# A change to a kernel

A Trainium2 kernel in raw Bass. Each change is traced through the code before it is run; then its result is given, and at the end why.

## The inputs

From the reference program:

~~~python
D_MODEL = 2048
BATCH = 1
SEQ = 256
DEPTH = 2
N_MIXERS = 2
GRID_W = 64
NORM_EPS = 1e-6
MLSTM_HEADS = 4
MLSTM_V_DIM = D_MODEL // MLSTM_HEADS
MLSTM_QK_DIM = MLSTM_V_DIM // 2
MLSTM_CHUNK = 128
MLSTM_F_BIAS_LO = 3.0
MLSTM_F_BIAS_HI = 6.0
MLSTM_IN = 2 * MLSTM_HEADS * MLSTM_QK_DIM + 2 * MLSTM_HEADS * MLSTM_V_DIM + 4 * MLSTM_HEADS
ATTN_HEAD_DIM = 128
ATTN_Q_HEADS = D_MODEL // ATTN_HEAD_DIM
ATTN_KV_HEADS = 4
ATTN_GROUPS = ATTN_Q_HEADS // ATTN_KV_HEADS
ATTN_Q_BLOCK = 128
ROPE_THETA = 10000.0
ATTN_IN = (ATTN_Q_HEADS + 2 * ATTN_KV_HEADS) * ATTN_HEAD_DIM
PEER_HEADS = 8
PEER_N_KEYS = 128
PEER_EXPERTS = PEER_N_KEYS ** 2
PEER_TOPK = 16
PEER_QUERY_DIM = 256
PEER_HALF = PEER_QUERY_DIM // 2
PEER_TOKEN_BLOCK = 128
PEER_V_SCALE = PEER_HEADS ** -0.5
kernel_name = "hybrid_mlstm_axialgqa_peer_encoder"
_drawn_inputs = setup_inputs
def setup_inputs(seed: int = 0) -> dict:
    key = jax.random.key(seed)
    ks = jax.random.split(key, 17)
    n_a = (DEPTH + N_MIXERS - 1) // N_MIXERS
    n_b = DEPTH // N_MIXERS
    f32 = jnp.float32
    nrm = lambda k, shape, scale: jax.random.normal(k, shape, f32) * scale
    gain = lambda k, shape: 1.0 + 0.05 * jax.random.normal(k, shape, f32)
    nq = ATTN_Q_HEADS * ATTN_HEAD_DIM
    f_bias = jnp.linspace(MLSTM_F_BIAS_LO, MLSTM_F_BIAS_HI, MLSTM_HEADS, dtype=f32)
    base = jnp.array([0.0, 1.0, 0.0, 1.0], f32)[:, None] * f_bias[None, :]
    return {
        'x': nrm(ks[0], (BATCH, SEQ, D_MODEL), 1.0),
        'ln_mix': gain(ks[1], (DEPTH, D_MODEL)),
        'ln_ffn': gain(ks[2], (DEPTH, D_MODEL)),
        'mlstm_w_in': nrm(ks[3], (n_a, D_MODEL, MLSTM_IN), D_MODEL ** -0.5),
        'mlstm_gate_bias': base[None] + nrm(ks[4], (n_a, 4, MLSTM_HEADS), 0.1),
        'mlstm_head_norm': gain(ks[5], (n_a, MLSTM_HEADS, MLSTM_V_DIM)),
        'mlstm_w_out': nrm(ks[6], (n_a, MLSTM_HEADS * MLSTM_V_DIM, D_MODEL), (MLSTM_HEADS * MLSTM_V_DIM) ** -0.5),
        'attn_w_in': nrm(ks[7], (n_b, D_MODEL, ATTN_IN), D_MODEL ** -0.5),
        'attn_q_norm': gain(ks[8], (n_b, ATTN_HEAD_DIM)),
        'attn_k_norm': gain(ks[9], (n_b, ATTN_HEAD_DIM)),
        'attn_w_out': nrm(ks[10], (n_b, nq, D_MODEL), nq ** -0.5),
        'peer_wq': nrm(ks[11], (DEPTH, D_MODEL, PEER_HEADS * PEER_QUERY_DIM), D_MODEL ** -0.5),
        'peer_k1': nrm(ks[12], (DEPTH, PEER_N_KEYS, PEER_HALF), PEER_HALF ** -0.5),
        'peer_k2': nrm(ks[13], (DEPTH, PEER_N_KEYS, PEER_HALF), PEER_HALF ** -0.5),
        'peer_u': nrm(ks[14], (DEPTH, PEER_EXPERTS, D_MODEL), D_MODEL ** -0.5),
        'peer_v': nrm(ks[15], (DEPTH, PEER_EXPERTS, D_MODEL), PEER_V_SCALE),
    }
def setup_inputs(seed=0):
    import zlib
    import numpy as np
    out = dict(_drawn_inputs(seed))
    spreads = {}
    factors = {'attn_q_norm': 4.857, 'attn_k_norm': 4.643}
    for name, (base, spread) in spreads.items():
        noise = np.random.default_rng([zlib.crc32(name.encode()), seed]).standard_normal(out[name].shape)
        drawn = base * np.exp(spread * noise) if base else spread * noise
        out[name] = __import__('jax').numpy.asarray(drawn.astype(out[name].dtype))
    for name, factor in factors.items():
        out[name] = (out[name] * factor).astype(out[name].dtype)
    return out
~~~

## The kernel

This version passes the check below. Parts that the changes do not touch are left out, as marked.

~~~python
import concourse.bass as bass
from concourse import mybir
from contextlib import ExitStack
import numpy as np
F32 = mybir.dt.float32
F32R = mybir.dt.float32r
U32 = mybir.dt.uint32
ALU = mybir.AluOpType
ACT = mybir.ActivationFunctionType
AX = mybir.AxisListType
P = 128
GRID_W = 64
# ... lines 13 to 53 left out
class Steps:
    def __init__(self, eng, sem):
        self.eng, self.sem, self.n, self.loop = eng, sem, 0, 0
    def did(self, ins):
        self.n += 1
        ins.then_inc(self.sem, 1)
        return self.loop + self.n
    def need(self, count):
        self.eng.wait_ge(self.sem, count)
def trunk_kernel(nc, consts, x, ln_mix, ln_ffn, m_w_in, m_gate_bias, m_head_norm, m_w_out,
                 a_w_in, a_q_norm, a_k_norm, a_w_out, wq, k1T, k2T, uv_tab, out):
    D = x.shape[-1]
    KT = D // P
    NB = x.shape[1] // P
# ... lines 68 to 74 left out
    HEADS = wq.shape[1]
    TOPK = 16
    CH = 512
    QK = KT // 4
    SLOT = QK * CH
    NUV = NDIAG = 6
    RING = 2 * NUV
    UNITS = NB * HEADS
    assert SLOT == D and NB == 2 and T == 256 and M_V == CH and DH == P
    with ExitStack() as ctx:
# ... lines 85 to 92 left out
        def sem(name):
            return ctx.enter_context(nc.semaphore(name))
        const = sb("const", C_KEPT)
        shared = sb("shared", 3072)
        x_sb = sb("x_sb", NB * D)
        actT_sb = sb_placed("actT_sb", KT * T)
        ring_sb = sb_placed("ring_sb", RING * SLOT)
        arena = sb("arena", 3 * NB * D)
        gain = sb("gain", D)
# ... lines 102 to 105 left out
        qkgain = sb("qkgain", 2 * P)
        ident = const[:, C_ID:C_ID + P]
        tri = [shared[:, M_TRI + d * P:M_TRI + (d + 1) * P] for d in range(2)]
        ones = shared[:, M_ONES:M_ONES + P]
        iota = const[:, C_IOTA:C_IOTA + 16]
# ... lines 111 to 118 stand in the diff
        w_gate_hi, w_gate_lo = (w_gate_parts[:, i * KT * 16:(i + 1) * KT * 16] for i in range(2))
        gatesT = ring[10][0:16, 0:T]
        xn = [arena[:, b * D:(b + 1) * D] for b in range(NB)]
        yT = arena[:, 2 * D:4 * D].rearrange("p (k t) -> p k t", t=T)
# ... lines 123 to 126 left out
        banks = [ctx.enter_context(nc.psum_tensor(f"bank{i}", [P, CH], F32)) for i in range(8)]
        acc, trb, mis = banks[0:4], banks[4:6], banks[6:8]
        consts_in, shared_in, gain_in = sem("consts_in"), sem("shared_in"), sem("gain_in")
        x_in = [sem("x_in0"), sem("x_in1")]
        keys_in, wg_in, qkg_in = sem("keys_in"), sem("wg_in"), sem("qkg_in")
        dve_done, act_done = sem("dve_done"), sem("act_done")
        ssq_ready, ms_ready, rstd_ready, xn_ready = sem("ssq_ready"), sem("ms_ready"), sem("rstd_ready"), sem("xn_ready")
        tr_full = [sem("tr_full_act"), sem("tr_full_dve")]
        tr_out = [sem("tr_out_act"), sem("tr_out_dve")]
        tr_hi = sem("tr_hi")
        w_landed = [sem(f"w_landed{j}") for j in range(4)]
        w_hi = sem("w_hi")
        w_lo = [sem(f"w_lo{j}") for j in range(4)]
        w_used = sem("w_used")
        first_full = sem("first_full")
        acc_out = sem("acc_out")
        y_ready, ssq4_ready = sem("y_ready"), sem("ssq4_ready")
        wg_hi, wg_lo, gT_full, gT_ready = sem("wg_hi"), sem("wg_lo"), sem("gT_full"), sem("gT_ready")
        gates_full, exp_in, exp_out, ls_ready, cum_full = (sem(n) for n in ("gates_full", "exp_in", "exp_out", "ls_ready", "cum_full"))
        a_ready, bc_full, bc_used = sem("a_ready"), sem("bc_full"), sem("bc_used")
        negm_ready, en_ready, decay_ready = sem("negm_ready"), sem("en_ready"), sem("decay_ready")
        s_full, s_used, p_ready = sem("s_full"), sem("s_used"), sem("p_ready")
        h_full, h_out, msh_ready, rh_ready, h_ready = (sem(n) for n in ("h_full", "h_out", "msh_ready", "rh_ready", "h_ready"))
        sq_ready, msq_ready, rq_ready, qk_ready = (sem(n) for n in ("sq_ready", "msq_ready", "rq_ready", "qk_ready"))
        as_full, amax_ready, ap_ready, an_ready, o_full, o_hi, o_out = (sem(n) for n in ("as_full", "amax_ready", "ap_ready", "an_ready", "o_full", "o_hi", "o_out"))
        wq_landed = [sem("wq_landed0"), sem("wq_landed1")]
        wq0_landed = [sem("wq0_landed0"), sem("wq0_landed1")]
        rq_full, rq_out, sc_full, sc_out = (sem(n) for n in ("rq_full", "rq_out", "sc_full", "sc_out"))
# ... lines 155 to 161 stand in the diff
        mproj = arena[:, :].rearrange("p (b n) -> p b n", b=NB)
        m_v = mproj[:, :, 2 * NQK:2 * NQK + NV]
        m_o = mproj[:, :, 2 * NQK + NV:2 * NQK + 2 * NV]
        m_h = mproj[:, :, 0:NV]
        m_qkT = ring_sb[:, 10 * SLOT:12 * SLOT].rearrange("p (k t) -> p k t", t=T)
# ... lines 167 to 174 left out
        h_junk = ring[10][:, 0:CH]
        a_k = arena[:, 0:1024].rearrange("p (b n) -> p b n", b=NB)
        a_v = arena[:, 1024:2048].rearrange("p (b n) -> p b n", b=NB)
        a_q = [arena[:, 2048 + i * 1024:3072 + i * 1024].rearrange("p (b n) -> p b n", b=NB) for i in range(2)]
        a_sq = arena[:, 4096:5120]
        a_t1 = arena[:, 5120:6144].rearrange("p (b h d) -> p b h d", b=NB, d=DH)
        a_t2 = arena[:, 6144:7168].rearrange("p (b h d) -> p b h d", b=NB, d=DH)
        a_qT = arena[:, 7168:11264].rearrange("p (k t) -> p k t", t=T)
        a_gcos, a_gsin = ([[shared[:, m * 512 + (2 * i + b) * P:m * 512 + (2 * i + b + 1) * P] for b in range(NB)]
                           for i in range(2)] for m in range(2))
        a_kT = ring[10][:, 0:A_KV * T].rearrange("p (k t) -> p k t", t=T)
        a_P = [ring[11][:, i * 512:(i + 1) * 512].rearrange("p (b s) -> p b s", b=NB) for i in range(2)]
        a_PT = [ring[11][:, 1024 + i * 512:1024 + (i + 1) * 512].rearrange("p (s t) -> p s t", s=NB) for i in range(2)]
# ... lines 188 to 212 left out
        LAYER_TILES = UNITS * TOPK
# ... lines 214 to 220 left out
        GR = {}
# ... lines 222 to 235 left out
        def wait_groups(eng, first, n):
            for par in range(2):
                last = max((g for g in range(first, first + n) if g % 2 == par), default=None)
                if last is not None:
                    eng.wait_ge(tr_out[par], last // 2 + 1)
        def copy_group(eng, copy, g, dst, cols=512, rows=P):
            eng.wait_ge(tr_full[g % 2], g // 2 + 1)
            src = trb[g % 2][0:rows, 0:cols]
            if len(dst.shape) == 3:
                src = src.rearrange("p (k t) -> p k t", t=dst.shape[2])
            copy(dst, src).then_inc(tr_out[g % 2], 1)
# ... lines 247 to 249 left out
        def y_group(l, c, b):
            return GR[f"n{2 * l + 1}"] + 2 * c + b
        def copy_y(eng, copy, l, c, b):
            copy_group(eng, copy, y_group(l, c, b), yT[:, 4 * c:4 * c + 4, b * P:(b + 1) * P])
        assert all(y_group(l, 0, 0) % 2 for l in range(2))
        SPLIT = {name: 8 * i for i, name in enumerate(("n0", "h", "n2"))}
        def hi_groups(act, copy, name, groups):
            for g in groups:
                at = GR[name] + g
                act.wait_ge(tr_full[at % 2], at // 2 + 1)
                copy(norm_dst(g, actT_hi), trb[at % 2][:, :].rearrange("p (k t) -> p k t", t=P)).then_inc(tr_hi, 1)
        def lo_groups(dve, name, groups):
            for g in groups:
                at = GR[name] + g
# ... lines 264 to 277 stand in the diff
            return (5, 7, 9) if u < HEADS else (2, 4, 6)
        def queries_at(u):
            return {7 + 2 * i: (u + 2, i) for i in range(4)} if u + 2 < HEADS else {}
        def scored_head(u):
            return u + 1 if 0 < u < HEADS - 1 else None
        QUERY_COPY_AT, SCORES_AT, SCORES_COPY_AT = 0, 1, 3
        W_CH = {"m_in": (0, 12), "m_out": (12, 4), "a_in": (16, 6), "a_out": (22, 4)}
        M_CHUNKS = 16
        ALL_CHUNKS = 26
        waits_passed = {"pool": sem("pool_waits_passed"), "dve": sem("dve_waits_passed")}
        def settle(eng):
            eng.sem_inc(waits_passed["pool" if eng is pool_engine[0] else "dve"], 1)
        pool_engine = [None]
        block = ctx.enter_context(nc.Block())
        @block.sync
        def _(sp):
            sp.dma_start(xb[0], x[0, 0:P, :]).then_inc(x_in[0], 16)
# ... lines 295 to 307 stand in the diff
                    if l:
                        sp.wait_ge(sc_out, HEADS + 1)
                    sp.dma_start(keysT[:, i * P:(i + 1) * P], keys[i][l]).then_inc(keys_in, 16)
                rows = wq.rearrange("l h p n -> (l h p) n")
                def load(h, slots=wq_slot, landed=wq_landed):
                    for i in range(2):
                        sp.dma_start(slots[i].rearrange("p k n -> p (k n)"),
                                     rows[bass.ds(h * P + l * HEADS * P, P), i * SLOT:(i + 1) * SLOT]).then_inc(landed[i], 16)
                load(0, wq0_slot, wq0_landed)
                load(1)
                with sp.Fori(2, HEADS) as h:
# ... lines 319 to 326 stand in the diff
            load_chunks(m_w_in[0], *W_CH["m_in"], skip=1)
            load_chunks(m_w_out[0], *W_CH["m_out"])
            sp.wait_ge(h_ready, 8)
# ... lines 330 to 337 stand in the diff
            load_queries(1)
            sp.wait_ge(x_out, 4 * (NB + 1))
            sp.dma_start(out[0, 0:P, :], xb[0]).then_inc(stored, 16)
            for n in range(4):
                sp.wait_ge(x_out, 4 * (NB + 1) + n + 1)
                sp.dma_start(out[0, P:2 * P, n * CH:(n + 1) * CH], xb[1][:, n * CH:(n + 1) * CH]).then_inc(stored, 16)
            sp.wait_ge(stored, 16 * 5)
        @block.gpsimd
        def _(pool):
# ... lines 347 to 351 left out
            def norm(s, blocks=range(NB)):
                for b in blocks:
                    pool.wait_ge(ms_ready, 2 * s + b + 1)
                    rsqrt_of(rstd[:, b:b + 1], ms[:, b:b + 1], 1).then_inc(rstd_ready, 1)
            def gathers(l):
                quarters = 4 + 4 * (M_CHUNKS if l == 0 else ALL_CHUNKS)
                for u in range(UNITS):
                    gu, par = l * UNITS + u, u % 2
                    pool.wait_ge(idx_ready, gu + 1)
# ... lines 361 to 368 stand in the diff
                        pool.wait_ge(v_used, gu * TOPK + (k + 1))
                        at = slot_of(gu, k)
                        nc.gpsimd.indirect_dma_start(
                            out=uv_slot[at], out_offset=None, in_=uv_rows,
                            in_offset=bass.IndirectOffsetOnAxis(ap=idx_cur[par][:, k:k + 1], axis=0),
                        ).then_inc(uv_landed[at], 16)
            def lo_chunks(first, end):
                with pool.Fori(first, end) as c:
                    lo_weights(pool, nc.gpsimd, c, range(4))
            norm(0)
            lo_chunks(1, 13)
            for b in range(NB):
                pool.wait_ge(msh_ready, b + 1)
                rsqrt_of(h_r[:, 4 * b:4 * b + 4], h_ms[:, 4 * b:4 * b + 4], 4).then_inc(rh_ready, 1)
# ... lines 383 to 390 stand in the diff
            norm(3, [0])
            gathers(1)
        @block.scalar
        def _(act):
            st = Steps(act, act_done)
            copy = nc.scalar.copy
            act.sem_inc(acc_out, 4)
# ... lines 398 to 400 left out
            def square(s, b):
                if s == 0:
                    act.wait_ge(x_in[b], 16)
                else:
                    act.wait_ge(x_out, 4 * (NB * (s // 2 - 1) + b + 1))
                nc.scalar.activation(xn[b], xb[b], ACT.Square, accum_out=ssq[:, b:b + 1]).then_inc(ssq_ready, 1)
            def square_part(l, c, b):
# ... lines 408 to 411 left out
                nc.scalar.activation(sq_junk, xb[b][:, c * CH:(c + 1) * CH], ACT.Square,
                                     accum_out=ssq4[:, 4 * b + c:4 * b + c + 1]).then_inc(ssq4_ready, 1)
            def output_chunks(l, first):
# ... lines 415 to 425 left out
            def project_chunk(dst, pair, par, func=ACT.Copy):
                c = pair * 2 + par
                split_ahead(c)
                for b in range(NB):
                    if b == 0:
                        act.wait_ge(first_full, c + 1)
                    else:
                        act.wait_ge(w_used, c * 4 + 8)
                    nc.scalar.activation(dst[:, b, bass.ds(pair * (2 * CH) + par * CH, CH)],
                                         acc[2 * par + b][:, :], func).then_inc(acc_out, 1)
            def project(dst, c0, c1, func=ACT.Copy):
                with act.Fori(c0 // 2, c1 // 2) as pair:
                    for par in range(2):
                        project_chunk(dst, pair, par, func)
# ... lines 440 to 447 left out
            act.wait_ge(xn_ready, 2)
# ... lines 449 to 451 left out
            copy(w_gate_hi[:, :], w_gate[:, :]).then_inc(wg_hi, 1)
# ... lines 453 to 472 left out
            for i in range(8):
                act.wait_ge(h_full, i + 1)
                b, head = i // 4, i % 4
                nc.scalar.copy(m_h[:, b, head * M_V:(head + 1) * M_V], acc[i % 4][:, :]).then_inc(h_out, 1)
# ... lines 477 to 486 left out
            def peer(l):
                def router_query(h, blocks=slice(0, NB)):
                    n = h + (l * (HEADS + 1) + 1) if blocks != slice(0, 1) else l * (HEADS + 1)
                    lo, hi = blocks.start, blocks.stop
                    act.wait_ge(rq_full, n + 1)
                    q_t = [t.rearrange("p (s t) -> p s t", s=2)[:, :, lo * P:hi * P] for t in (q_T[:, :], mis[0][:, :])]
                    nc.scalar.copy(*q_t).then_inc(rq_out, 1)
                def router_scores(h, blocks=slice(0, NB)):
                    n = h + (l * (HEADS + 1) + 1) if blocks != slice(0, 1) else l * (HEADS + 1)
# ... lines 496 to 498 left out
                    for b in range(lo, hi):
                        dst = scur[:, :] if (h, hi) == (0, 1) else scores_bh[:, b, h * (2 * P):(h + 1) * (2 * P)]
                        last = nc.scalar.activation(dst, mis[1][:, b * 2 * P:(b + 1) * 2 * P], ACT.Copy,
                                                    scale=rstd[:, b:b + 1])
                    last.then_inc(sc_out, 1)
                def gate_exp(gu):
                    act.wait_ge(top_ready, gu + 1)
                    nc.scalar.activation(g_exp[:, :], c_top[:, :], ACT.Exp, bias=negmax[:, :],
                                         accum_out=g_sum[:, :]).then_inc(gexp_ready, 1)
                def unit(u):
                    gu = l * UNITS + u
                    head = scored_head(u)
                    for k in range(TOPK):
                        if k == choice_at(u)[1] + 1 and u < UNITS - 1:
                            gate_exp(gu + 1)
                        act.wait_ge(tanh_in, gu * TOPK + k + 1)
                        nc.scalar.activation(e_th[:, k:k + 1], e_in[:, k:k + 1], ACT.Tanh, scale=GELU_C).then_inc(tanh_out, 1)
                        act.wait_ge(w_ready, gu * TOPK + k + 1)
                        act.wait_ge(v_used, gu * TOPK + (k + 1))
                        nc.scalar.activation(diag[slot_of(gu, k)][:, :], ident, ACT.Copy,
                                             scale=e_w[:, k:k + 1]).then_inc(diag_ready, 1)
                        if head is not None and k == QUERY_COPY_AT:
# ... lines 521 to 526 stand in the diff
                            act.wait_ge(bank_done, 3 * (NB * l + b) + n + 1)
                        else:
                            act.wait_ge(v_used, NUV + (l * UNITS + (b + 1) * HEADS) * TOPK)
                        nc.scalar.copy(xb[b][:, n * CH:(n + 1) * CH], acc[n][:, :]).then_inc(x_out, 1)
                base = l * UNITS
                square_part(l, 3, 0)
                router_query(0, slice(0, 1))
                router_scores(0, slice(0, 1))
                copy_y(act, copy, l, 2, 1)
                gate_exp(base)
                square_part(l, 3, 1)
                copy_y(act, copy, l, 3, 1)
                router_query(0, slice(1, 2))
                router_scores(0, slice(1, 2))
# ... lines 541 to 544 left out
                    load_gain(3)
                for u in range(HEADS):
                    unit(u)
                results(0)
                if l == 0:
                    square(2, 0)
                for u in range(HEADS, UNITS):
# ... lines 552 to 563 stand in the diff
                if n:
                    act.wait_ge(msq_ready, n)
                for b in range(NB):
                    if b == 0:
                        act.wait_ge(first_full, c + 1)
                    else:
                        act.wait_ge(w_used, 4 + 4 * c + 4)
                    nc.scalar.activation(a_sq[:, b * CH:(b + 1) * CH], acc[2 * (c % 2) + b][:, :],
                                         ACT.Square).then_inc(sq_ready, 1)
            def copy_queries(c):
                for g in (2 * c, 2 * c + 1):
                    if aqT(g) % 2 == 0:
                        copy_group(act, copy, aqT(g), a_qT[:, 2 * g:2 * g + 2, :])
            hi_weights(act, 17, range(3))
            square_heads(16, 0)
            hi_weights(act, 17, [3])
            hi_weights(act, 18, range(2))
            for g in range(2):
                if (GR["akT"] + g) % 2 == 0:
                    copy_group(act, copy, GR["akT"] + g, a_kT[:, 2 * g:2 * g + 2, :])
            hi_weights(act, 18, [2])
            act.wait_ge(w_used, 4 + 4 * 17 + 4)
            for b in range(NB):
                nc.scalar.copy(a_v[:, b, :], acc[2 + b][:, :]).then_inc(acc_out, 1)
            hi_weights(act, 18, [3])
            hi_weights(act, 19, range(3))
# ... lines 590 to 596 left out
            for h in range(A_HEADS + 2):
# ... lines 598 to 610 left out
                if h >= 2:
                    act.wait_ge(o_full, h - 1)
                    nc.scalar.copy(actT_hi[:, h - 2, :], acc[(h - 2) % 4][:, 0:T]).then_inc(o_hi, 1)
                if h == 4:
                    copy_queries(3)
                    hi_weights(act, 22, [3])
            hi_weights(act, 23, range(3))
# ... lines 618 to 620 left out
        def _(pe):
            mm, tp = nc.tensor.matmul, nc.tensor.transpose
            pe.sem_inc(w_used, 4)
            pe.sem_inc(v_used, NUV)
            pe.wait_ge(consts_in, 16)
            def norm(s, name, b):
                pe.wait_ge(xn_ready, 2 * s + b + 1)
                transposes(name, xn[b], b)
            def transposed_group(name, src, g):
                at, q = GR[name] + g, g % 4
                wait_bank(pe, at)
                for i in range(4):
                    f = 4 * q + i
                    last = tp(trb[at % 2][:, i * P:(i + 1) * P], src[:, f * P:(f + 1) * P], ident)
                last.then_inc(tr_full[at % 2], 1)
            def transposes(name, src, b, ready=None):
                for g in range(4 * b, 4 * b + 4):
                    if ready is not None:
# ... lines 639 to 645 stand in the diff
                    if b == 0:
                        pe.wait_ge(w_lo[j], c + 1)
                    for k in range(QK):
                        x_hi, x_lo = (t[:, QK * j + k, b * P:(b + 1) * P] for t in (actT_hi, actT_lo))
                        w_hi_k, w_lo_k = (t[j][:, k * CH:(k + 1) * CH] for t in (w_hi_of, w_lo_of))
                        for i, (xp, wp) in enumerate(((x_hi, w_hi_k), (x_hi, w_lo_k), (x_lo, w_hi_k))):
                            last = mm(acc[2 * par + b][:, :], xp, wp, start=(j == 0 and k == 0 and i == 0),
                                      stop=(j == 3 and k == QK - 1 and i == 2), skip_group_check=True)
                    if b == 1:
                        last.then_inc(w_used, 1)
                    elif j == 3:
                        last.then_inc(first_full, 1)
                def by_quarters(c, par):
                    for j in range(4):
                        for b in range(NB):
                            quarter(c, par, b, j)
                        if after is not None:
                            after(c, j)
                def by_blocks(c):
                    for b, j in ((0, 0), (0, 1), (0, 2), (0, 3), (1, 0), (1, 1), (1, 2), (1, 3)):
                        quarter(c, c % 2, b, j)
                        within(b, j)
                if second is not None:
                    for b, j in ((0, 0), (0, 1), (1, 0), (1, 1), (0, 2), (1, 2), (0, 3), (1, 3)):
# ... lines 670 to 675 stand in the diff
                if after is not None:
                    for c in range(first, stop):
                        by_quarters(c, c % 2)
                elif first < stop:
                    with pe.Fori(first // 2, stop // 2) as pair:
                        for par in range(2):
                            by_quarters(pair * 2 + par, par)
                if within is not None:
                    by_quarters(end - 2, 0)
                    by_blocks(end - 1)
            ROUTER_PARTS = [(side, half) for side in range(2) for half in range(2)]
            def router(l, h, parts):
                for side, half in parts:
                    if side == 0:
                        pe.wait_ge(wq_landed[half], h * 16 + l * (HEADS - 1) * 16)
# ... lines 691 to 693 left out
                if parts[-1] == ROUTER_PARTS[-1]:
                    last.then_inc(rq_full, 1)
            def first_router(l, b, chunks):
# ... lines 697 to 704 left out
                if chunks[-1] == 3:
                    last.then_inc(rq_full, 1)
# ... lines 707 to 723 left out
            def y_behind(l, first):
                def after(c, j):
# ... lines 726 to 729 left out
            def last_chunk(l):
                def within(b, j):
# ... lines 732 to 769 left out
            for g in range(8):
                wait_bank(pe, GR["qk"] + g)
# ... lines 772 to 774 left out
                last.then_inc(tr_full[(GR["qk"] + g) % 2], 1)
            project(4, 6)
            pe.wait_ge(a_ready, 1)
            wait_bank(pe, GR["a"])
            for b in range(NB):
                last = tp(trb[GR["a"] % 2][0:8, b * P:(b + 1) * P], ga[:, b * 8:(b + 1) * 8], ident)
            last.then_inc(tr_full[GR["a"] % 2], 1)
            wait_groups(pe, GR["a"], 1)
# ... lines 783 to 788 left out
            wait_groups(pe, GR["qk"], 8)
# ... lines 790 to 800 left out
            for h in range(M_HEADS):
                wait_bank(pe, GR["pt"] + h)
# ... lines 803 to 806 left out
                last.then_inc(tr_full[(GR["pt"] + h) % 2], 1)
            pe.wait_ge(acc_out, 4 + 24)
            wait_groups(pe, GR["pt"], M_HEADS)
            for i in range(8):
# ... lines 811 to 814 left out
                for s in range(NB):
                    last = mm(acc[i % 4][:, :], m_PT[:, head, s, b * P:(b + 1) * P],
# ... lines 817 to 821 left out
            project(12, 16, second=lambda: transposes("h", m_h[:, 1], 1, h_ready), within=last_chunk(0),
                    after=y_behind(0, 12))
            def peer(l):
                def seed(b):
                    for n in range(4):
                        mm(acc[n][:, :], ident, xb[b][:, n * CH:(n + 1) * CH], start=True, stop=False,
                           skip_group_check=True)
                def unit(u):
                    gu, end = l * UNITS + u, u % HEADS == HEADS - 1
                    for k in range(TOPK):
# ... lines 832 to 834 left out
                        if scored_head(u) is not None and k == SCORES_AT:
                            router_scores(l, scored_head(u))
                        at = slot_of(gu, k)
                        pe.wait_ge(diag_ready, gu * TOPK + (k + 1))
                        pe.wait_ge(uv_landed[at], 16 * uses(gu, k))
                        for n in range(4):
                            last = mm(acc[n][:, :], diag[slot_of(gu, k)][:, :], v_slot[at][:, n * CH:(n + 1) * CH],
                                      start=False, stop=end and k == TOPK - 1, skip_group_check=True)
# ... lines 843 to 848 stand in the diff
                first_router(l, 1, (3,))
                seed(0)
                router_scores(l, 0, (1,))
                router(l, 1, ROUTER_PARTS)
                router_scores(l, 1)
                for u in range(HEADS):
                    unit(u)
                pe.wait_ge(x_out, 4 * (NB * l + 1))
                seed(1)
# ... lines 858 to 865 stand in the diff
                    head, b = i // 2, i % 2
                    last = tp(trb[at % 2][:, i * P:(i + 1) * P], src[:, b, head * P:(head + 1) * P], ident)
                last.then_inc(tr_full[at % 2], 1)
            def transposed_queries(c):
# ... lines 870 to 872 left out
            def between(c, j):
                if c == 17 and j == 2:
                    pe.wait_ge(qk_ready, 2)
                    for g in range(2):
# ... lines 877 to 883 stand in the diff
                    pe.wait_ge(ap_ready, 2 * (h - 1))
                for b in range(NB):
                    last = mm(mis[h % 2][:, b * T:(b + 1) * T], a_qT[:, h, b * P:(b + 1) * P],
                              a_kT[:, h // (A_HEADS // A_KV), :], start=True, stop=True, skip_group_check=True)
# ... lines 888 to 891 left out
            for h in range(A_HEADS + 1):
                if h + 2 < A_HEADS:
                    a_scores(h + 2)
                if h == 4:
                    transposed_queries(3)
                    wait_groups(pe, GR["aqT_last"], 2)
# ... lines 898 to 905 left out
                if h >= 1:
# ... lines 907 to 913 left out
                    for s in range(NB):
                        last = mm(acc[o % 4][:, 0:T], a_v[:, s, kv * P:(kv + 1) * P],
# ... lines 916 to 918 left out
            project(22, 26, within=last_chunk(1), after=y_behind(1, 22))
            peer(1)
        @block.vector
        def _(dve):
            v = nc.vector
# ... lines 924 to 932 stand in the diff
                                       op0=ALU.mult, op1=ALU.mult).then_inc(xn_ready, 1)
            def side_top(l, su, heads_seen):
                dve.wait_ge(sc_out, heads_seen)
                if su:
# ... lines 937 to 977 left out
            def chosen(gu):
                dve.wait_ge(top_ready, gu + 1)
# ... lines 980 to 990 left out
                if gu > 0:
                    dve.wait_ge(idx_taken, gu)
                v.scalar_tensor_tensor(out=idx_next[:, :], in0=sel_if[:, 0:16], scalar=float(P),
                                       in1=sel_if[:, 16:32], op0=ALU.mult, op1=ALU.add).then_inc(idx_ready, 1)
                dve.wait_ge(gexp_ready, gu + 1)
                need(did(v.reciprocal(g_rec[:, :], g_sum[:, :])))
                did(v.tensor_scalar(gate_next[:, :], g_exp[:, :], g_rec[:, :], None, ALU.mult))
            def add_output(first, l, split=None):
                stage, gain_no = 2 * l + 1, 2 * l + 2
                def add_part(c, b):
                    if b == 0:
                        dve.wait_ge(first_full, first + c + 1)
                    else:
                        dve.wait_ge(w_used, 4 + 4 * (first + c) + 4)
                    cols = slice(c * CH, (c + 1) * CH)
                    v.tensor_tensor(xb[b][:, cols], acc[2 * (c % 2) + b][:, :], xb[b][:, cols], ALU.add).then_inc(acc_out, 1)
                    dve.wait_ge(acc_out, 4 + 2 * (first + c) + b + 1)
                    v.tensor_tensor(xn[b][:, cols], xb[b][:, cols], gain[:, cols], ALU.mult).then_inc(y_ready, 1)
                def mean_square(b):
                    dve.wait_ge(ssq4_ready, 8 * l + 6 + b + 1)
                    need(did(v.tensor_reduce(ssq[:, b:b + 1], ssq4[:, 4 * b:4 * b + 4], AX.X, ALU.add)))
                    v.tensor_scalar(ms[:, b:b + 1], ssq[:, b:b + 1], 1.0 / D, EPS, ALU.mult, ALU.add).then_inc(ms_ready, 1)
                dve.wait_ge(gain_in, 16 * (gain_no + 1))
# ... lines 1014 to 1027 left out
            def scale_block(l, b):
# ... lines 1029 to 1032 left out
                v.tensor_scalar(xn[b], xn[b], rstd[:, b:b + 1], None, ALU.mult).then_inc(xn_ready, 1)
# ... lines 1034 to 1042 left out
            v.tensor_tensor(w_gate_lo[:, :], w_gate[:, :], w_gate_hi[:, :].bitcast(F32),
                            ALU.subtract).then_inc(wg_lo, 1)
            dve.wait_ge(gT_full, 1)
            copy(gatesT[:, :], mis[0][0:16, 0:T]).then_inc(gT_ready, 1)
# ... lines 1047 to 1072 left out
            v.tensor_tensor(w4(ga), g_i, w4(mis[1]), ALU.subtract).then_inc(a_ready, 1)
# ... lines 1074 to 1086 left out
            v.tensor_tensor(m_nm[:, :].rearrange("p (x b) -> p x b", b=NB),
                            m_negM[:, :].rearrange("p (x b) -> p x b", b=NB),
                            gB[:, :].rearrange("p (b x) -> p x b", b=NB), ALU.subtract).then_inc(negm_ready, 1)
# ... lines 1090 to 1122 left out
            for b in range(NB):
# ... lines 1124 to 1134 left out
                lo_groups(dve, "h", range(4 * b, 4 * b + 4))
            add_output(12, 0)
            def peer(l):
                def unit(u):
                    gu, b, more = l * UNITS + u, u // HEADS, u < UNITS - 1
                    need(st.n)
                    if gu:
                        dve.wait_ge(w_ready, gu * TOPK)
                    need(did(v.tensor_scalar(gate_cur[:, :], gate_next[:, :], 0.5, None, ALU.mult)))
                    def expert(k):
                        at, c = slot_of(gu, k), slice(k, k + 1)
                        dve.wait_ge(uv_landed[at], 16 * uses(gu, k))
                        v.tensor_tensor_reduce(u_slot[at], u_slot[at], xn[b], 1.0, 0.0, ALU.mult, ALU.add,
                                               dots[:, c]).then_inc(dot_done, 1)
                        dve.wait_ge(dot_done, gu * TOPK + k + 1)
# ... lines 1150 to 1154 left out
                        dve.wait_ge(tanh_out, gu * TOPK + k + 1)
                        v.scalar_tensor_tensor(out=e_w[:, c], in0=e_th[:, c], scalar=1.0, in1=e_p[:, c],
                                               op0=ALU.add, op1=ALU.mult).then_inc(w_ready, 1)
                    values_at, pairs_at, chosen_at = choice_at(u)
                    if u % HEADS == 0:
                        dve.wait_ge(xn_ready, 2 * (2 * l + 1) + b + 1)
                    for k in range(TOPK):
# ... lines 1162 to 1167 stand in the diff
                        if more and k == pairs_at:
                            pair_top(gu + 1, pairs)
                        if more and k == chosen_at:
                            chosen(gu + 1)
# ... lines 1172 to 1185 stand in the diff
                for b in range(NB):
                    g2 = qkgain[:, i * P:(i + 1) * P].rearrange("p (e two) -> p e two", two=2)
                    s2 = a_gsin[i][b].rearrange("p (e two) -> p e two", two=2)
                    sin = const[:, C_SIN + b * 64:C_SIN + (b + 1) * 64]
# ... lines 1190 to 1194 left out
            HC = CH // DH
# ... lines 1196 to 1201 left out
            def rotate_products(c, n, b, i):
                dve.wait_ge(sq_ready, 2 * n + b + 1)
                x4 = acc[2 * (c % 2) + b][:, :].rearrange("p (h d) -> p h d", d=DH)
# ... lines 1205 to 1266 left out
            def output_lo(h):
                dve.wait_ge(o_hi, h + 1)
                v.tensor_tensor(actT_lo[:, h, :], acc[h % 4][:, 0:T], actT_hi[:, h, :].bitcast(F32),
                                ALU.subtract).then_inc(o_out, 1)
# ... lines 1271 to 1336 left out
~~~

## The check

Each version is built for the chip and then run in the instruction-level simulator with its race detector on. The run must end, and the outputs must be finite and agree with the reference within bounds. A version can fail by a data race, a semaphore race, a deadlock, NaN or inf, wrong values, a read of memory that it has not written, or a refusal by the build. The simulator fills memory that was never written with NaN and refuses most reads of bytes that still belong to an earlier tile.

## Change 1, to the kernel above

~~~diff
--- before.py
+++ after.py
@@ -111,8 +111,8 @@
         xb = [x_sb[:, b * D:(b + 1) * D] for b in range(NB)]
         ring = [ring_sb[:, s * SLOT:(s + 1) * SLOT] for s in range(RING)]
         w_parts = parts_in("w_parts", 8 * SLOT, "ring_sb")
-        w_lo_of = [w_parts[:, j * SLOT:(j + 1) * SLOT] for j in range(4)]
-        w_hi_of = [w_parts[:, (4 + j) * SLOT:(5 + j) * SLOT] for j in range(4)]
+        w_lo_of = [w_parts[:, 2 * j * SLOT:(2 * j + 1) * SLOT] for j in range(4)]
+        w_hi_of = [w_parts[:, (2 * j + 1) * SLOT:(2 * j + 2) * SLOT] for j in range(4)]
         actT_hi = parts_in("actT_hi", KT * T, "actT_sb")[:, :].rearrange("p (k t) -> p k t", t=T)
         actT_lo = parts_in("actT_lo", KT * T, "ring_sb", 8 * SLOT)[:, :].rearrange("p (k t) -> p k t", t=T)
         w_gate_parts = parts_in("w_gate_parts", 2 * KT * 16, "ring_sb", 11 * SLOT)
@@ -155,7 +155,7 @@
         top_ready, gexp_ready, idx_ready, idx_taken = (sem(n) for n in ("top_ready", "gexp_ready", "idx_ready", "idx_taken"))
         uv_landed = [sem(f"uv_landed{s}") for s in range(NUV)]
         dot_done = sem("dot_done")
-        v_used = sem("v_used")
+        v_used, gathers_out = sem("v_used"), sem("gathers_out")
         bank_done = sem("bank_done")
         tanh_in, tanh_out, w_ready, diag_ready = sem("tanh_in"), sem("tanh_out"), sem("w_ready"), sem("diag_ready")
         x_out, stored = sem("x_out"), sem("stored")
@@ -264,14 +264,24 @@
                 dve.wait_ge(tr_hi, SPLIT[name] + g + 1)
                 nc.vector.tensor_tensor(norm_dst(g, actT_lo), trb[at % 2][:, :].rearrange("p (k t) -> p k t", t=P),
                                         norm_dst(g, actT_hi).bitcast(F32), ALU.subtract).then_inc(tr_out[at % 2], 1)
+        def w_raw(c, j):
+            if isinstance(c, int) and c == 16:
+                return arena[:, (2 + j) * D:(3 + j) * D]
+            if isinstance(c, int) and c == 17 and j < 2:
+                return ring[10 + j]
+            return ring[2 * j]
         def hi_weights(act, c, quarters):
             for j in quarters:
+                if isinstance(c, int) and c == 16:
+                    act.wait_ge(v_used, NUV + LAYER_TILES - 3 + j)
+                if isinstance(c, int) and c == 17 and j < 2:
+                    act.wait_ge(w_used, c * 4 + (j + 1))
                 act.wait_ge(w_landed[j], c * 16 + 16)
-                nc.scalar.copy(w_hi_of[j], ring[j]).then_inc(w_hi, 1)
+                nc.scalar.copy(w_hi_of[j], w_raw(c, j)).then_inc(w_hi, 1)
         def lo_weights(eng, ops, c, quarters):
             for j in quarters:
                 eng.wait_ge(w_hi, c * 4 + (j + 1))
-                ops.tensor_tensor(w_lo_of[j], ring[j], w_hi_of[j].bitcast(F32), ALU.subtract).then_inc(w_lo[j], 1)
+                ops.tensor_tensor(w_lo_of[j], w_raw(c, j), w_hi_of[j].bitcast(F32), ALU.subtract).then_inc(w_lo[j], 1)
         def qkT_dst(g):
             return m_qkT[:, 2 * g:2 * g + 2, :]
         def choice_at(u):
@@ -295,13 +305,14 @@
             sp.dma_start(const[:, :], consts[:, 0:C_KEPT]).then_inc(consts_in, 16)
             sp.dma_start(gain[:, :], ln_mix[0].partition_broadcast(P)).then_inc(gain_in, 16)
             sp.dma_start(xb[1], x[0, P:2 * P, :]).then_inc(x_in[1], 16)
+            def load_quarter(w, columns, dst, j):
+                sp.dma_start(dst.rearrange("p (k n) -> p k n", n=CH),
+                             w[j * CH:(j + 1) * CH, columns].rearrange("(k p) n -> p k n", p=P)).then_inc(w_landed[j], 16)
             def load_chunks(w, first, n, column=0, skip=0):
                 with sp.Fori(skip, n) as c:
                     for j in range(4):
                         sp.wait_ge(w_used, c * 4 + (4 * first + j + 1))
-                        src = w[j * CH:(j + 1) * CH, bass.ds(c * CH + column * CH, CH)]
-                        sp.dma_start(ring[j].rearrange("p (k n) -> p k n", n=CH),
-                                     src.rearrange("(k p) n -> p k n", p=P)).then_inc(w_landed[j], 16)
+                        load_quarter(w, bass.ds(c * CH + column * CH, CH), ring[2 * j], j)
             def load_queries(l):
                 keys = [k1T, k2T]
                 for i in range(2):
@@ -319,8 +330,7 @@
                     sp.wait_ge(rq_full, h + (l * (HEADS + 1) + 1))
                     load(h)
             for j in range(4):
-                sp.dma_start(ring[j].rearrange("p (k n) -> p k n", n=CH),
-                             m_w_in[0, j * CH:(j + 1) * CH, 0:CH].rearrange("(k p) n -> p k n", p=P)).then_inc(w_landed[j], 16)
+                load_quarter(m_w_in[0], slice(0, CH), ring[2 * j], j)
             sp.dma_start(w_gate[:, :].rearrange("p (k n) -> p k n", n=16),
                          m_w_in[0, :, 2 * NQK + 2 * NV:].rearrange("(k p) n -> p k n", p=P)).then_inc(wg_in, 16)
             sp.dma_start(bias[:, :], m_gate_bias[0].rearrange("t h -> (t h)").partition_broadcast(P)).then_inc(wg_in, 16)
@@ -330,8 +340,16 @@
             load_queries(0)
             for i, g in enumerate((a_q_norm, a_k_norm)):
                 sp.dma_start(qkgain[:, i * P:(i + 1) * P], g[0].partition_broadcast(P)).then_inc(qkg_in, 16)
-            sp.wait_ge(v_used, NUV + LAYER_TILES - 2)
-            load_chunks(a_w_in[0], W_CH["a_in"][0], 2, 4)
+            sp.wait_ge(rq_full, HEADS + 1)
+            sp.wait_ge(gathers_out, 1)
+            for j in range(4):
+                load_quarter(a_w_in[0], slice(4 * CH, 5 * CH), w_raw(16, j), j)
+            sp.wait_ge(v_used, NUV + LAYER_TILES - 4)
+            for j in range(2):
+                load_quarter(a_w_in[0], slice(5 * CH, 6 * CH), w_raw(17, j), j)
+            for j in range(2, 4):
+                sp.wait_ge(w_used, 4 * 17 + j + 1)
+                load_quarter(a_w_in[0], slice(5 * CH, 6 * CH), w_raw(17, j), j)
             load_chunks(a_w_in[0], W_CH["a_in"][0] + 2, 4)
             load_chunks(a_w_out[0], *W_CH["a_out"])
             sp.wait_ge(o_full, A_HEADS)
@@ -361,8 +379,10 @@
                     nc.gpsimd.tensor_copy(idx_cur[par][:, :], idx_next[:, :]).then_inc(idx_taken, 1)
                     pool.wait_ge(idx_taken, gu + 1)
                     for k in range(TOPK):
-                        if u == 0 and k < 2:
-                            pool.wait_ge(w_used, quarters - 2 + 2 * k)
+                        if u == 0 and k < 4:
+                            pool.wait_ge(w_used, quarters - 3 + k)
+                        if l == 0 and u == HEADS + 1 and k == 2:
+                            norm(2, [0])
                         if u == 0 and k == FIRST_QUERY_SLOT:
                             norm(2 * l + 1, [1])
                             pool.wait_ge(rq_full, l * (HEADS + 1) + 2)
@@ -383,8 +403,10 @@
             lo_chunks(13, 16)
             norm(1, [0])
             gathers(0)
-            norm(2)
-            lo_weights(pool, nc.gpsimd, 16, [2, 3])
+            pool.sem_inc(gathers_out, 1)
+            lo_weights(pool, nc.gpsimd, 16, range(2))
+            norm(2, [1])
+            lo_weights(pool, nc.gpsimd, 16, [3])
             for n in range(5):
                 pool.wait_ge(msq_ready, n + 1)
                 rsqrt_of(q_r[:, 8 * n:8 * n + 8], q_ms[:, :], 8).then_inc(rq_ready, 1)
@@ -521,6 +543,10 @@
                             router_query(head)
                         if head is not None and k == SCORES_COPY_AT:
                             router_scores(head)
+                        if gu == UNITS - 1 and k >= 12:
+                            hi_groups(act, copy, "n2", [k - 12])
+                        if gu == UNITS - 1 and k >= 13:
+                            hi_weights(act, 16, [k - 13])
                 def results(b):
                     for n in range(4):
                         if n < 3:
@@ -552,12 +578,9 @@
                     unit(u)
                 results(1)
             peer(0)
-            hi_weights(act, 16, [0])
-            hi_groups(act, copy, "n2", range(0, 4))
             square(2, 1)
-            hi_weights(act, 16, [1, 2])
+            hi_weights(act, 16, [3])
             hi_groups(act, copy, "n2", range(4, 8))
-            hi_weights(act, 16, [3])
             act.wait_ge(xn_ready, 6)
             load_gain(4)
             def square_heads(c, n):
@@ -639,7 +662,7 @@
                         pe.wait_ge(ready, g + 1)
                     transposed_group(name, src, g)
                 wait_groups(pe, GR[name] + 4 * b, 4)
-            def project(first, end, second=None, within=None, after=None):
+            def project(first, end, second=None, within=None, after=None, opening=None):
                 def quarter(c, par, b, j):
                     if j == 0:
                         pe.wait_ge(acc_out, c * 2 + (b + 1))
@@ -670,6 +693,10 @@
                         if (b, j) == (1, 0):
                             second()
                         quarter(first, 0, b, j)
+                    by_quarters(first + 1, 1)
+                    first += 2
+                if opening is not None:
+                    opening(lambda b, j: quarter(first, 0, b, j))
                     by_quarters(first + 1, 1)
                     first += 2
                 stop = end - 2 if within is not None else end
@@ -843,6 +870,9 @@
                             if end and k == TOPK - 1 and n < 3:
                                 last.then_inc(bank_done, 1)
                         last.then_inc(v_used, 1)
+                        if gu == UNITS - 1 and 10 <= k < 14:
+                            pe.wait_ge(xn_ready, 5)
+                            transposed_group("n2", xn[0], k - 10)
                 base = l * UNITS
                 first_router(l, 1, (0, 1, 2))
                 y_transposes(l, 3, 1)
@@ -858,8 +888,6 @@
                 for u in range(HEADS, UNITS):
                     unit(u)
             peer(0)
-            norm(2, "n2", 0)
-            pe.wait_ge(x_out, 4 * NB)
             def transposed_heads(at, src):
                 wait_bank(pe, at)
                 for i in range(4):
@@ -877,7 +905,22 @@
                         transposed_heads(GR["akT"] + g, a_k[:, :, 2 * g * P:(2 * g + 2) * P])
                 if c >= 19 and j == 2:
                     transposed_queries(c - 19)
-            project(16, 22, second=lambda: norm(2, "n2", 1), after=between)
+            def keys_first(quarter):
+                wait_groups(pe, GR["n2"], 4)
+                pe.wait_ge(x_out, 4 + 1)
+                for j in range(3):
+                    quarter(0, j)
+                pe.wait_ge(xn_ready, 6)
+                for g in (4, 5):
+                    transposed_group("n2", xn[1], g)
+                quarter(0, 3)
+                for g in (6, 7):
+                    transposed_group("n2", xn[1], g)
+                pe.wait_ge(x_out, 4 * NB)
+                for j in range(4):
+                    wait_groups(pe, GR["n2"] + 4 + j, 1)
+                    quarter(1, j)
+            project(16, 22, opening=keys_first, after=between)
             wait_groups(pe, GR["akT"], 8)
             def a_scores(h):
                 if h >= 2:
@@ -924,9 +967,13 @@
             st = Steps(dve, dve_done)
             did, need = st.did, st.need
             copy = v.tensor_copy
-            def norm(s, b, gain_no):
+            def norm_ms(s, b):
                 dve.wait_ge(ssq_ready, s + b + 1)
                 v.tensor_scalar(ms[:, b:b + 1], ssq[:, b:b + 1], 1.0 / D, EPS, ALU.mult, ALU.add).then_inc(ms_ready, 1)
+            def norm(s, b, gain_no):
+                norm_ms(s, b)
+                norm_rows(s, b, gain_no)
+            def norm_rows(s, b, gain_no):
                 dve.wait_ge(rstd_ready, 2 * s + b + 1)
                 dve.wait_ge(gain_in, 16 * (gain_no + 1))
                 v.scalar_tensor_tensor(out=xn[b], in0=xb[b], scalar=rstd[:, b:b + 1], in1=gain[:, :],
@@ -1162,6 +1209,13 @@
                         expert(k)
                         if u == 2 and k == 12:
                             scale_block(l, 1)
+                        if gu == HEADS + 1 and k == 0:
+                            norm_ms(2, 0)
+                        if gu == UNITS - 1 and k == 8:
+                            norm_rows(2, 0, 3)
+                        if gu == UNITS - 1 and k >= 12:
+                            dve.wait_ge(v_used, NUV + LAYER_TILES - 5)
+                            lo_groups(dve, "n2", [k - 12])
                         if more and k == values_at:
                             head = min(u + 1, HEADS - 1)
                             pairs = side_top(l, u + 1, l * (HEADS + 1) + head + 2)
@@ -1172,14 +1226,10 @@
                 for u in range(UNITS):
                     unit(u)
             peer(0)
-            norm(2, 0, 3)
+            lo_weights(dve, v, 16, [2])
+            norm(2, 1, 3)
+            lo_groups(dve, "n2", range(4, 8))
             dve.wait_ge(v_used, NUV + LAYER_TILES)
-            lo_groups(dve, "n2", range(0, 2))
-            lo_weights(dve, v, 16, [0])
-            lo_groups(dve, "n2", range(2, 4))
-            norm(2, 1, 3)
-            lo_weights(dve, v, 16, [1])
-            lo_groups(dve, "n2", range(4, 8))
             dve.wait_ge(qkg_in, 32)
             need(did(v.tensor_scalar(qkgain[:, 0:P], qkgain[:, 0:P], DH ** -0.5, None, ALU.mult)))
             for i in range(2):
~~~

### Trace

1. Hunks in diff order.
 - `w_lo_of[j]` moves to ring slot 2j and `w_hi_of[j]` to 2j+1.
 - Semaphore `gathers_out` is new.
 - `w_raw` gives the raw place of a quarter: chunk 16 in arena (2+j)D, chunk 17 j<2 in `ring[10+j]`, otherwise `ring[2*j]`. `hi_weights` gains waits on `v_used` and `w_used`.
 - SP: `load_quarter`. Chunk 16 is loaded after `rq_full` and `gathers_out`, and chunk 17 j<2 after `v_used`.
 - Pool: slot waits for k<4, `norm(2,[0])` inside the gathers, a new tail order.
 - ACT: n2 hi copies and chunk 16 hi copies inside unit 15.
 - PE: n2 transposes of block 0 inside unit 15, then `opening=keys_first`.
 - DVE: `norm` is split into `norm_ms` and `norm_rows`, `lo_groups` sit in unit 15, new tail.

2. Ring layout against the gathers. Is each ring pair free when its gather starts? The definition of `slot_of` is left out. The old waits (66, 68 at k=0,1) fit tile k on ring slots 2k, 2k+1, with each layer starting at slot 0. In layer 0 `quarters` is 68, so the waits are 65, 66, 67, 68. Chunk 15 quarter j brings `w_used` to 4+60+j+1 = 65+j. In layer 1 `quarters` is 108, giving 105..108, and chunk 25 gives 105+j. Both match pair (2k, 2k+1).

3. Last tiles of layer 0, with slot = tile mod 6: 250→4, 251→5, 252→0, 253→1, 254→2, 255→3. Tile t done means `v_used` = 7+t. `lo_groups` waits for 257 (tile 250), which frees ring 8, 9 where `actT_lo` lies. SP waits for 258 (tile 251), which frees ring 10, 11 for chunk 17 j<2. `hi_weights(16, j)` waits for 259+j (tile 252+j), which frees ring 2j, 2j+1. All three sets are exact.

4. Chunk 16 raw lies in arena 2D:6D. Is `yT` at 2D:4D dead? Routers give two `rq_full` for head 0 and seven for heads 1..7, so 9, and `sp.wait_ge(rq_full, HEADS + 1)` is that count. The occupants of 4D:6D are in left-out lines; the wq slots would fit and are covered by the same count. Later `a_sq` and `a_t1` overwrite 4096:6144. They start after `first_full` 17, and PE reaches that only after `w_lo[0..3]` ≥ 17, so the raw data has been read.

5. Early norm of block 0. `ssq_ready` is 3 after `square(2, 0)`, and `norm_ms` waits for 2+0+1 = 3. `ms_ready` becomes 5, and Pool waits for 5 at unit 9, k=2. DVE gives it after tile 144, which Pool issued before that point, so there is no cycle. `rstd[:, 0:1]` is rewritten there; `scored_head` ends at unit 6, so `router_scores` no longer reads it. `rstd_ready` = 5 is awaited by `norm_rows`. The experts that read `xn[0]` are those of units 0..7, and unit 15 k=8 is later on DVE.

6. Deadlock in unit 15? PE does group 0 after tile 250 and group 1 after tile 251. Group 2, after tile 252, needs the bank of group 0 drained. That takes the ACT hi copy at k=12 (after diag 252) and the DVE lo copy at k=12 (after expert 12, `v_used` 257). Neither needs PE beyond tile 251. Group 3 needs the k=13 copies; ACT makes its hi copy before `hi_weights(16,[0])`, whose wait of 259 is tile 252. ACT at k=15 waits for 261, tile 254, and diag 254 and 255 are already written. Pool's gather 255 needs 256, tile 249, and then `gathers_out` rises. It advances.

7. `keys_first`. Accumulator `acc[0]` is free after x_out 4+1 = 5, and `acc[1]` after 8, awaited before `quarter(1, j)`. Groups 4, 5 need the banks of 2, 3, drained by `wait_groups(..., 4)`. Quarter (1, j) uses k = 4j..4j+3, which is group 4+j, awaited singly. The quarter (0,3) needs `w_lo[3]`: ACT does square(2,1), then hi 3; DVE does lo 2, then norm; Pool does norm(2,[1]), then lo 3. No loop.

8. Chunk 17 in its new place. For j<2 ACT waits for `w_used` 69 and 70, which are chunk 16 quarters 0 and 1, before overwriting the hi slots. `a_kT` in ring 10 is written only after PE passes chunk 17 j=2, hence after `w_lo[0]`, `w_lo[1]` ≥ 18. The bytes are in order.

9. The landing semaphores. Chunk 16 quarter j takes `w_landed[j]` from 256 to 272, and ACT waits with `act.wait_ge(w_landed[j], c * 16 + 16)` = 272. Could another increment meet it? The old loader waited for `w_used` of the previous chunk's quarter before issuing, so the earlier load had landed and its wait had passed. Now SP issues the four chunk 16 loads, waits only for `v_used` 258, and issues chunk 17 j=0 and 1 on the same `w_landed[0]` and `w_landed[1]`.

10. Does `v_used` ≥ 258 imply that chunk 16 landed, or that ACT's wait for 272 passed? Tile 251 needs its gather and diag 251. ACT meets the wait for 272 at k=13, after diag 253. PE needs no chunk 16 data for tile 251. So two DMAs, 16 increments each, can be outstanding on `w_landed[0]`, with the wait for 272 still ahead. The Trainium skill's DMA page says that a DMA's engines finish independently, that completion on one issuing engine is not FIFO, and that two in-flight DMAs sharing a semaphore let a wait pass before the first has landed. Being issued by SP in order does not help. For j=2,3 the waits 71 and 72 are chunk 16's own uses, so those are ordered.

11. Is there a link from elsewhere? `gathers_out` precedes the chunk 16 loads and says nothing on their end. `rq_full` likewise. The rest of this program keeps concurrent loads apart (`wq0_landed` against `wq_landed`, `x_in0` against `x_in1`) or waits for the total (`qkg_in` 32, `stored` 80). The new pair does neither.

12. Weighing. Addresses, slot counts, PSUM drains and engine cycles close. The fault found is that ACT's wait for 272 on `w_landed[0]` and `w_landed[1]` can be met partly by chunk 17's increments. The missing order holds on every schedule, while wrong bytes would come only on some. The expected report is a semaphore race. The doubt is whether the detector treats loads from one queue as ordered; the left-out buffer placements are a smaller doubt.

Verdict before the run: it fails with a semaphore race (chance of passing: 35 in 100).

### Result

The version failed with a semaphore race.

~~~text
SemaphoreRace: Activation (I-4299) waits for semaphore $119 w_landed0 >= 272, which can be met by SP (I-181) (incremented it to 272) and also by SP (I-186) (incremented it to 288): on hardware the wait may pass after either.
~~~

## Trying a fix

Steps 9 and 10 found this: I-181, to 272, is chunk 16's load and I-186, to 288, is chunk 17's. The repair can order the second after the first's increments; SP waiting for 272 before reissuing covers `w_landed[0]` and `w_landed[1]` and keeps every later count.

~~~diff
--- before.py
+++ after.py
@@ -347,4 +347,5 @@
             sp.wait_ge(v_used, NUV + LAYER_TILES - 4)
             for j in range(2):
+                sp.wait_ge(w_landed[j], 16 * 17)
                 load_quarter(a_w_in[0], slice(5 * CH, 6 * CH), w_raw(17, j), j)
             for j in range(2, 4):
~~~

Chunk 17's increments now follow those that bring each semaphore to 272, so Activation's wait can no longer be met by a mixture of the two. Quarters 2 and 3 already wait for 71 and 72 on `w_used`. The new waits need only loads issued earlier, so no cycle appears. The remaining risk is a second fault hidden by this one, likely in the left-out placements of `actT_sb` or the arena; a pass is the likelier outcome. Chance of passing: 70 in 100.

The patched version passed the check.

The run bears out that the order of the two loads was the fault the check reported; it was not run on a chip. The patch cures it: SP issues chunk 17 quarter j only once chunk 16 quarter j has landed. It gives up the overlap of those two loads for quarters 0 and 1. Another way (not run) would be a separate semaphore for each of chunk 16's quarters 0 and 1, with the later counts on `w_landed[0]` and `w_landed[1]` lowered by 16. The forecast's risk in `actT_sb` or the arena was a guess at left-out lines.

## Why change 1 failed

For a wait for at least a count, an increment that it does not count but that could stand in for one that it counts is safe only when ordered after the wait, or after the increments that it counts. Neither held here. In the passing kernel `load_chunks` supplied the order: each load waited for `w_used`, which came from the previous chunk's own quarter.

A chip would be exposed too (not run): ACT could copy arena bytes that have not landed.

The trace in hindsight. The verdict was right, and steps 9 and 10 decided it. One value is safe but not tight, with no effect on the finding: step 7 says "`acc[1]` after 8", but the copy of `acc[1]` is the sixth `x_out`; 8 is only what the code awaits. Steps 2 and 3 rested on the left-out `slot_of` ("each layer starting at slot 0", "slot = tile mod 6"), and step 4 guessed at the query slots ("would fit"). The failing result settles one doubt of step 12: the detector does not treat the increments of these two loads from SP's queue as ordered. The other, over the left-out buffer placements, it left open; with the patched version the check found no fault there.

To carry over. Where two loads share a semaphore and a wait counts only the first, check that the first has landed, or that the wait has passed, before the second is issued. A wait that only proves the destination free does not order the two increments.
